# A change to a kernel

A Trainium2 kernel in raw Bass for eight cores. Each change is traced through the code before it is run; then its result is given, and at the end why.

## The inputs

From the reference program:

~~~python
D_MODEL = 1024
BATCH = 2
SEQ = 8192
DEPTH = 1
MEM_LEN = 256
CONV_CH = 512
CONV_WIDTH = 31
N_HEADS = 8
N_KV_HEADS = 2
HEAD_DIM = 64
GQ = N_HEADS // N_KV_HEADS
ATTN_W = N_HEADS * HEAD_DIM
KV_W = N_KV_HEADS * HEAD_DIM
WINDOW = 128
BLOCK = 128
D_MIX = CONV_CH + ATTN_W
D_IN = 2 * CONV_CH + ATTN_W + 2 * KV_W
MEM_HEADS = 4
MEM_HEAD_DIM = D_MODEL // MEM_HEADS
N_GROUPS = 4
EXPERTS_PER_GROUP = 4
N_EXPERTS = N_GROUPS * EXPERTS_PER_GROUP
TOP_K = 2
D_EXPERT = D_MODEL // 2
ALPHA = (2.0 * DEPTH) ** 0.25
BETA = (8.0 * DEPTH) ** -0.25
LN_EPS = 1e-5
kernel_name = 'hybrid_conformer_swa_sink_memory_hmoe'
def setup_inputs(seed: int = 0) -> dict:
    key = jax.random.key(seed)
    ks = jax.random.split(key, 26)
    L = DEPTH
    def nrm(k, shape, scale):
        return jax.random.normal(k, shape, jnp.float32) * scale
    return {
        'x': nrm(ks[0], (BATCH, SEQ, D_MODEL), 1.0),
        'mem': nrm(ks[1], (BATCH, MEM_LEN, D_MODEL), 1.0),
        'w_in': nrm(ks[2], (L, D_MODEL, D_IN), D_MODEL ** -0.5),
        'b_in': nrm(ks[3], (L, D_IN), 0.01),
        'w_dw': nrm(ks[4], (L, CONV_WIDTH, CONV_CH), CONV_WIDTH ** -0.5),
        'b_dw': nrm(ks[5], (L, CONV_CH), 0.01),
        'g_conv_norm': 1.0 + nrm(ks[6], (L, CONV_CH), 0.02),
        'b_conv_norm': nrm(ks[7], (L, CONV_CH), 0.01),
        'attn_sinks': nrm(ks[8], (L, N_HEADS), 0.5),
        'w_out': nrm(ks[9], (L, D_MIX, D_MODEL), BETA * D_MIX ** -0.5),
        'g_ln1': 1.0 + nrm(ks[10], (L, D_MODEL), 0.02),
        'b_ln1': nrm(ks[11], (L, D_MODEL), 0.01),
        'w_mq': nrm(ks[12], (L, D_MODEL, D_MODEL), D_MODEL ** -0.5),
        'w_mkv': nrm(ks[13], (L, D_MODEL, 2 * D_MODEL), D_MODEL ** -0.5),
        'w_mo': nrm(ks[14], (L, D_MODEL, D_MODEL), BETA * D_MODEL ** -0.5),
        'g_ln2': 1.0 + nrm(ks[15], (L, D_MODEL), 0.02),
        'b_ln2': nrm(ks[16], (L, D_MODEL), 0.01),
        'w_group': nrm(ks[17], (L, D_MODEL, N_GROUPS), D_MODEL ** -0.5),
        'b_group': nrm(ks[18], (L, N_GROUPS), 0.01),
        'w_router': nrm(ks[19], (L, N_GROUPS, D_MODEL, EXPERTS_PER_GROUP), D_MODEL ** -0.5),
        'b_router': nrm(ks[20], (L, N_GROUPS, EXPERTS_PER_GROUP), 0.01),
        'w_gate': nrm(ks[21], (L, N_EXPERTS, D_MODEL, D_EXPERT), D_MODEL ** -0.5),
        'w_up': nrm(ks[22], (L, N_EXPERTS, D_MODEL, D_EXPERT), D_MODEL ** -0.5),
        'w_down': nrm(ks[23], (L, N_EXPERTS, D_EXPERT, D_MODEL), BETA * D_EXPERT ** -0.5),
        'g_ln3': 1.0 + nrm(ks[24], (L, D_MODEL), 0.02),
        'b_ln3': nrm(ks[25], (L, D_MODEL), 0.01),
    }
~~~

## The kernel

This version passes the check below. Parts that the changes do not touch are left out, as marked.

~~~python
import numpy as np
from contextlib import ExitStack
import concourse.bass as bass
import concourse.mybir as mybir
from concourse.bass_utils import run_bass_kernel_spmd
F32, BF16 = mybir.dt.float32, mybir.dt.bfloat16
I32, U8, F16 = mybir.dt.int32, mybir.dt.uint8, mybir.dt.float16
ds = bass.ds
AF = mybir.ActivationFunctionType
ALU = mybir.AluOpType
AX = mybir.AxisListType
NCORES = 8
D = 1024
SEQ = 8192
TOK = 2048
NG = 4
GT = 512
HALO = 128
XW = HALO + TOK
ALPHA = 2.0 ** 0.25
EPS = 1e-5
NEG = -30000.0
NSEM = 100
# ... lines 24 to 29 stand in the diff
        self.ap = ap
        self.w = None
        self.r = {}
        self.dsem = None
        self.dcnt = 0
        self.name = name
class Eng:
    def __init__(self, name, sem):
        self.name = name
        self.sem = sem
        self.count = 0
        self.observed = {}
        self.ops = []
class Sched:
    def __init__(self, nc, stack):
# ... lines 45 to 48 left out
        self.engs = {}
        for n in ("pe", "act", "dve", "pool", "sp"):
            self.engs[n] = Eng(n, self.newsem("e_" + n))
        self.pending_dma = {}
        pool = list(self.sem_pool)
        with self.nc.Block() as block:
            @block.sync
            def _(h):
# ... lines 57 to 61 left out
    def _collect(self, e, reads, writes):
        deps = {}
        def add(tok, raw):
            if tok is None:
                return
            sem, val = tok
            if sem is e.sem:
                if e.name == "pe":
                    return
            k = sem.name if hasattr(sem, "name") else id(sem)
            k = id(sem)
            if e.observed.get(k, 0) >= val:
                return
            if k not in deps or deps[k][1] < val:
                deps[k] = (sem, val)
        for t in reads:
            add(t.w, True)
        for t in writes:
            add(t.w, False)
            for tok in t.r.values():
                add(tok, False)
        waits = list(deps.values())
        for sem, val in waits:
            e.observed[id(sem)] = val
        return waits
    def op(self, eng, fn, reads=(), writes=(), inc=True, attach=True):
        e = self.engs[eng]
        waits = self._collect(e, reads, writes)
        if inc:
            e.count += 1
            tok = (e.sem, e.count)
        else:
            tok = (e.sem, e.count + 1)
        for t in reads:
            t.r[id(e.sem)] = tok
        for t in writes:
            t.w = tok
            t.r = {}
        esem = e.sem
        can_attach = attach and eng in ("act", "dve", "pool")
        def emit(h):
            ws = list(waits)
            last = ws.pop() if (ws and can_attach) else None
            for sem, val in ws:
                h.wait_ge(sem, val)
            ins = fn(h)
            if last is not None:
                ins._wait_ge(last[0], last[1])
            if inc:
                ins.then_inc(esem, 1)
        e.ops.append(emit)
    def dma(self, queue, out_ap, in_ap, reads=(), writes=(), sem_tile=None, track=True, after=(),
            **kw):
# ... lines 115 to 121 stand in the diff
        st.dcnt += 1
        tok = (st.dsem, 16 * st.dcnt)
        for t in reads:
            t.r[id(st.dsem)] = tok
# ... lines 126 to 128 left out
        if track:
            self.pending_dma[id(st.dsem)] = tok
        dsem = st.dsem
        def emit(h):
            for sem, val in waits:
                h.wait_ge(sem, val)
            fn(h).then_inc(dsem, 16)
        e.ops.append(emit)
    def wait_all_dma(self, eng="sp"):
# ... lines 138 to 140 left out
        def emit(h):
            for sem, val in toks:
                h.wait_ge(sem, val)
        e.ops.append(emit)
    def flush(self):
        self.wait_all_dma("sp")
# ... lines 147 to 155 left out
def build_program():
# ... lines 157 to 159 left out
        return dt(name, list(shape), dtype, kind="ExternalInput").ap()
# ... lines 161 to 177 left out
    wexp = din("wexp", [16, 128, 12288])
# ... lines 179 to 183 left out
    x2b = dt("x2b", [TOK, D], BF16, kind="Internal").ap()
# ... lines 185 to 187 left out
    with ExitStack() as stack:
        S = Sched(nc, stack)
        ec = stack.enter_context
        def sb(name, shape, dtype, st=None):
            return (st or stack).enter_context(nc.sbuf_tensor(name, list(shape), dtype))
# ... lines 193 to 222 left out
        cst_t, dw_t, rc_t = T(name="consts"), T(name="dw"), T(name="rc")
# ... lines 224 to 226 left out
        for dst, src, t_ in plist:
            S.dma("sp", dst[:], src, writes=[], sem_tile=t_)
        for t_ in (par_t, dw_t, rc_t):
            t_.w = (t_.dsem, 16 * t_.dcnt)
        sinkexp = sb("sinkexp", [128, 4], F32)
        sinkexp_t = T(name="sinkexp")
        S.op("act", lambda h: h.activation(out=sinkexp[:], in_=par_sinks[:], func=AF.Exp),
# ... lines 234 to 250 stand in the diff
                          :, p * 4096:(p + 1) * 4096],
                      wexp[e, :, p * 4096:(p + 1) * 4096], after=after, writes=[], sem_tile=t_, track=False,
# ... lines 253 to 267 stand in the diff
        def colsl(c):
            return slice(c * 128, (c + 1) * 128)
        def layernorm(z_ap, z_t, nch, ones_ap, outs, tmp, ntok=GT, post=None):
            for c in range(nch):
                ln_pre(z_ap, z_t, c, tmp, ntok)
            ln_post(z_ap, z_t, nch, ones_ap, outs, tmp, ntok, post)
        def ln_pre(z_ap, z_t, c, tmp, ntok=GT, cast_eng="dve"):
            zb, zb_t, z2b, z2b_t = tmp[0:4]
            if cast_eng == "act":
                S.op("act", lambda h, c=c: h.activation(out=zb[:, c, :ntok], in_=z_ap(c), func=AF.Copy),
# ... lines 278 to 327 left out
            tt_ = sb(pfx + "tt", [128, 2, GT], F32, st)
            return (zb, [T() for _ in range(nch)], z2b, [T() for _ in range(nch)], rstd, T(), nmr, nmr_t,
                    msq, msq_t, tt_, [T() for _ in range(2)])
        with ExitStack() as st:
# ... lines 332 to 361 left out
            yc_t = [T() for _ in range(4)]
# ... lines 363 to 370 left out
            def load_kv(n):
                S.dma("pool", wkv[n % 2][:], w_mkv[:, n * 512:(n + 1) * 512].rearrange("(c p) m -> p c m", p=128),
                      writes=[wkv_t[n % 2]], sem_tile=wkv_t[n % 2])
            def mem_kv(n):
                w = wkv[n % 2]
                if n < 2:
                    for c in range(4):
                        pb, pb_t = bank()
# ... lines 379 to 384 left out
                else:
                    for mc in range(2):
                        pb, pb_t = bank()
# ... lines 388 to 397 left out
            def load_x(gi):
                src = xT[:, HALO + gi * GT: HALO + (gi + 1) * GT]
                S.dma("pool", xb[gi % 2][:, :, :], src.rearrange("(c p) t -> p c t", p=128), writes=[xb_t[gi % 2]],
                      sem_tile=xb_t[gi % 2])
            def load_win(n):
                S.dma("pool", win[:, :, n * 256:(n + 1) * 256],
                      w_in[:, n * 256:(n + 1) * 256].rearrange("(c p) m -> p c m", p=128), writes=[win_t[n]],
                      sem_tile=win_t[n])
# ... lines 406 to 451 left out
            S.dma("pool", xh[:], xT[:, 0:HALO].rearrange("(c p) t -> p c t", p=128), writes=[xh_t], sem_tile=xh_t)
            for n in (4, 5):
                load_win(n)
            S.dma("pool", cst[:], consts, writes=[cst_t], sem_tile=cst_t)
            S.dma("pool", msk[:], masks, writes=[msk_t], sem_tile=msk_t)
            build_diag(0)
            build_diag(1)
            for gi in range(NG):
# ... lines 460 to 471 left out
                if gi + 1 < NG:
                    load_x(gi + 1)
                if gi == 0:
                    S.dma("pool", memb[:], memT.rearrange("(c p) t -> p c t", p=128), writes=[memb_t],
                          sem_tile=memb_t)
                    load_kv(0)
                if gi < 3:
                    load_kv(gi + 1)
                else:
# ... lines 481 to 487 stand in the diff
                        build_diag(2 + j)
                kv(xb[buf], xb_t[buf], GT, 128, 1, kb_t, vb_t)
                for j in range(4):
                    pq, pq_t = bank()
                    proj((8 + j) * 128, xb[buf], xb_t[buf], 0, GT, pq, pq_t)
# ... lines 493 to 495 left out
                if gi == 0:
                    halo()
                g = gi
                gc = slice(g * GT, (g + 1) * GT)
                def conv_chunk(j):
                    pc, pc_t = bank()
                    for tap in range(31):
                        mm(pc[:, :], pc_t, diag[:, j * 31 + tap, :], hbuf[:, j, 2 + tap:2 + tap + GT],
                           [diag_t[j], hh_t[j], hb_t[j]], tap == 0, tap == 30)
                    S.op("act", lambda h, j=j, pc=pc: h.activation(
# ... lines 506 to 513 stand in the diff
                              lambda c, gc=gc: ymix[:, c, gc], lambda c, g=g: ymT[c][g])], lt)
                def scores(b):
                    bp = b % 2
                    first = (g == 0 and b == 0)
                    qv = qb[:, :, b * 128:(b + 1) * 128]
# ... lines 519 to 531 left out
                def pv(b):
# ... lines 533 to 535 left out
                    pl_, pl_t = bank()
                    n = 0
                    for kv in range(2):
                        for po in range(2):
                            idx = kv * 2 + po
                            slot = b + po
# ... lines 542 to 575 left out
        with ExitStack() as st:
# ... lines 577 to 580 left out
            for q4 in range(4):
                S.dma("pool", wmq[:, :, q4 * 256:(q4 + 1) * 256],
                      w_mq[:, q4 * 256:(q4 + 1) * 256].rearrange("(c p) m -> p c m", p=128),
                      writes=[wmq_t[q4]], sem_tile=wmq_t[q4])
            for hf in range(2):
                S.dma("pool", wmo[:, :, hf * 512:(hf + 1) * 512],
                      w_mo[:, hf * 512:(hf + 1) * 512].rearrange("(c p) m -> p c m", p=128),
                      writes=[wmo_t[hf]], sem_tile=wmo_t[hf])
            NXT = 12
            xt = sb("xt", [128, NXT, D], F32, st)
            xt_l = [T() for _ in range(NXT)]
            xt_t = [T() for _ in range(NXT)]
            xt_s = [T() for _ in range(4)]
            def load_xt(g):
                for q in range(4):
                    tt = 4 * g + q
                    S.dma("sp", xt[:, tt % NXT, :], xtok[tt * 128:(tt + 1) * 128, :], writes=[xt_t[tt % NXT]],
                          sem_tile=xt_l[tt % NXT])
            load_xt(0)
            lng = sb("lng", [128, 4, D], F32, st)
            lng_t = T()
            for i in range(4):
                S.dma("sp", lng[:, i, :], lnrow[:, i * D:(i + 1) * D].to_broadcast([128, D]), writes=[],
                      sem_tile=lng_t)
            wrt = sb("wrt", [128, 8, 20], F32, st)
            S.dma("sp", wrt[:], w_rt.rearrange("p (c n) -> p c n", c=8), writes=[], sem_tile=lng_t)
# ... lines 607 to 615 stand in the diff
            qm_t = [T() for _ in range(8)]
            pmb = sb("pmb", [128, 2, 2, GT], BF16, st)
            pm_t = [[T(), T()], [T(), T()]]
            rl = sb("rl", [128, 2, GT], F32, st)
            rl_t = [T(), T()]
# ... lines 621 to 623 left out
            lnst_t = [T() for _ in range(8)]
            def skew(n, stages):
                ns = len(stages)
                for step in range(n + ns - 1):
                    for s_ in reversed(range(ns)):
                        i = step - s_
                        if 0 <= i < n:
                            stages[s_](i)
            def ln_stages(g, gi):
                lb = 2 * gi
                def s_b(q):
                    m = lnst[:, lb + q, :]
                    t_ = lnst_t[lb + q]
                    S.op("act", lambda h: h.activation(out=m[:, 15:16], in_=m[:, 14:15], func=AF.Ln),
                         reads=[t_], writes=[t_])
                    S.op("act", lambda h: h.activation(out=m[:, 16:17], in_=m[:, 15:16], func=AF.Exp, scale=-0.5),
                         reads=[t_], writes=[t_])
                    S.op("dve", lambda h: h.scalar_tensor_tensor(out=m[:, 17:18], in0=m[:, 12:13], scalar=-1.0,
                                                                 in1=m[:, 16:17], op0=ALU.mult, op1=ALU.mult),
                         reads=[t_], writes=[t_])
                def s_c(q):
                    m = lnst[:, lb + q, :]
                    i = (4 * g + q) % NXT
                    S.op("act", lambda h: h.activation(out=xt[:, i, :], in_=xt[:, i, :], func=AF.Identity,
                                                       scale=m[:, 16:17], bias=m[:, 17:18]),
                         reads=[lnst_t[lb + q], xt_t[i]], writes=[xt_t[i]])
                def s_d(q):
                    i = (4 * g + q) % NXT
                    S.op("dve", lambda h: h.tensor_tensor(out=xt[:, i, :], in0=xt[:, i, :], in1=lng[:, gi, :],
                                                          op=ALU.mult),
                         reads=[lng_t, xt_t[i]], writes=[xt_t[i]])
# ... lines 655 to 662 stand in the diff
                i = tt % NXT
                for hf in range(2):
                    pb, pb_t = bank()
                    hs = slice(hf * 512, (hf + 1) * 512)
                    for k in range(8):
                        mm(pb[:, :], pb_t, lhs(k), wt(hf)[:, k, :], [wt_t[hf]] + rd(k), k == 0, k == 7)
                    S.op("dve", lambda h, pb=pb, hs=hs: h.scalar_tensor_tensor(
                        out=xt[:, i, hs], in0=xt[:, i, hs], scalar=ALPHA, in1=pb[:, :], op0=ALU.mult, op1=ALU.add),
                        reads=[pb_t, xt_t[i]], writes=[xt_t[i]])
                m = lnst[:, lb + q, :]
                for hf in range(2):
                    S.op("dve", lambda h, hf=hf: h.bn_stats(out=m[:, 6 * hf:6 * hf + 6],
                                                            in_=xt[:, i, hf * 512:(hf + 1) * 512]),
                         reads=[xt_t[i]], writes=[lnst_t[lb + q]])
                S.op("dve", lambda h: h.bn_aggr(out=m[:, 12:14], in_=m[:, 0:12]), reads=[lnst_t[lb + q]],
# ... lines 678 to 704 stand in the diff
                    for k in range(8):
                        mm(pb[:, :], pb_t, wmq[:, k, colsl(c)], x1T[:, k, :], [wmq_t[c // 2], x1T_t], k == 0, k == 7)
                    S.op("act", lambda h, c=c, pb=pb: h.activation(out=qm[:, c, :], in_=pb[:, :], func=AF.Copy),
                         reads=[pb_t], writes=[qm_t[c]])
            def s3(g):
# ... lines 710 to 719 left out
                def pvh(hd):
                    par = hd % 2
                    pl_, pl_t = bank()
# ... lines 723 to 728 left out
                    for dc in range(2):
# ... lines 730 to 733 left out
                        S.op("dve", lambda h, po_=po_, dc=dc: h.tensor_tensor(
                            out=qm[:, 2 * hd + dc, :], in0=po_[:, :], in1=rl[:, par, :], op=ALU.mult),
# ... lines 736 to 741 left out
            def s4(g):
                def s_a(q):
                    ln_a(g, q, 4, lambda k: qm[:, k, q * 128:(q + 1) * 128],
                         lambda hf: wmo[:, :, hf * 512:(hf + 1) * 512], wmo_t, lambda k: [qm_t[k]])
# ... lines 746 to 754 stand in the diff
            def router(g):
                for q in range(4):
                    tt = 4 * g + q
                    i = tt % NXT
                    b2 = q % 2
                    for hf in range(2):
                        pb, pb_t = bank()
                        for j in range(4):
                            k = hf * 4 + j
                            S.op("pe", lambda h, pb=pb, k=k, j=j, i=i: h.transpose(
                                out=pb[:, j * 128:(j + 1) * 128], in_=xt[:, i, k * 128:(k + 1) * 128],
                                identity=idf[:]),
                                reads=[xt_t[i], par_t], writes=[pb_t], inc=(j == 3))
                        S.op("act" if hf else "dve",
# ... lines 769 to 773 left out
                             reads=[pb_t], writes=[x2T_t[b2][hf]])
                    pb, pb_t = bank()
                    for k in range(8):
                        mm(pb[:, 0:20], pb_t, x2T[:, b2, k, :], wrt[:, k, :], [x2T_t[b2][k // 4], lng_t],
                           k == 0, k == 7)
                    S.op("dve", lambda h, pb=pb, tt=tt: h.tensor_tensor(out=lg[:, tt, :], in0=pb[:, 0:20],
                                                                        in1=par_brt[:, :], op=ALU.add),
                         reads=[pb_t, rc_t], writes=[lg_t])
                    if g == 0:
                        tl = 4 * (NG - 1) + q
# ... lines 784 to 790 stand in the diff
            def run4(g):
                s_a, fin = s4(g)
                skew(4, [s_a] + ln_stages(g, 2) + [fin])
            run1(0)
            tr1(0)
# ... lines 796 to 801 stand in the diff
                    router(g - 1)
                run4(g)
# ... lines 804 to 822 stand in the diff
                S.dma("sp", lng3[:, i, :], lnrow[:, (4 + i) * D:(5 + i) * D].to_broadcast([128, D]), writes=[],
                      sem_tile=lng3_t)
            lng3_t.w = (lng3_t.dsem, 16 * lng3_t.dcnt)
            i48 = rc[:, 0:48]
# ... lines 827 to 831 left out
            ones48 = rc[:, 512:560]
            R = sb("R", [128, 16, 48], F32, st)
# ... lines 834 to 845 left out
            tr = R[:, :, 23]
# ... lines 847 to 886 left out
            QI = sb("QI", [128, 256], I32, st)
            Q_t = T()
            def qop(eng, fn, reads=(), writes=()):
                S.op(eng, fn, reads=[Q_t, rc_t] + list(reads), writes=[Q_t] + list(writes))
# ... lines 891 to 899 left out
            nbi = QI[:, 0:16]
            posi = sb("posi", [128, 32], I32, st)
            posi_t = T()
            pli = QI[:, 16:48]
            pbi = QI[:, 48:80]
            qop("dve", lambda h: h.tensor_tensor_scan(C, smask, to[:, 0:256], 0.0, op0=ALU.mult, op1=ALU.add),
                reads=[to_t])
            qop("dve", lambda h: h.tensor_tensor(out=pf, in0=C, in1=rk[:, 0:256], op=ALU.add), reads=[rk_t])
            qop("dve", lambda h: h.tensor_tensor(out=pf, in0=pf, in1=to[:, 0:256], op=ALU.subtract), reads=[to_t])
# ... lines 909 to 914 stand in the diff
            qop("dve", lambda h: h.scalar_tensor_tensor(
                out=pf.rearrange("p (e t) -> p e t", t=16), in0=bexc.unsqueeze(2).to_broadcast([128, 16, 16]),
                scalar=128.0, in1=pf.rearrange("p (e t) -> p e t", t=16), op0=ALU.mult, op1=ALU.add))
            for c in range(2):
                qop("dve", lambda h, c=c: h.tensor_tensor(out=pt2, in0=pf, in1=M12[:, c, :], op=ALU.mult),
                    reads=[R_t])
                qop("dve", lambda h, c=c: h.tensor_reduce(out=posf[:, 16 * c:16 * c + 16],
                                                          in_=pt2.rearrange("p (e t) -> p t e", t=16),
                                                          axis=AX.X, op=ALU.add))
            qop("dve", lambda h: h.tensor_copy(out=posi[:], in_=posf), writes=[posi_t])
            qop("dve", lambda h: h.tensor_scalar(pli, posi[:], 127, None, op0=ALU.bitwise_and), reads=[posi_t])
            qop("dve", lambda h: h.tensor_scalar(pbi, posi[:], 7, None, op0=ALU.arith_shift_right), reads=[posi_t])
# ... lines 927 to 931 left out
            S.op("dve", lambda h: h.tensor_tensor(out=Am[:], in0=i48.unsqueeze(1).to_broadcast([128, 32, 48]),
                                                  in1=pbf.unsqueeze(2).to_broadcast([128, 32, 48]),
                                                  op=ALU.is_equal), reads=[Q_t, rc_t], writes=[Am_t])
            S.op("dve", lambda h: h.tensor_tensor(out=Am[:], in0=Am[:],
                                                  in1=tval.unsqueeze(2).to_broadcast([128, 32, 48]),
                                                  op=ALU.mult), reads=[Am_t, rc_t], writes=[Am_t])
            S.op("dve", lambda h: h.tensor_tensor(out=Bm[:], in0=i128.unsqueeze(1).to_broadcast([128, 32, 128]),
                                                  in1=plf.unsqueeze(2).to_broadcast([128, 32, 128]),
                                                  op=ALU.is_equal), reads=[Q_t, rc_t], writes=[Bm_t])
            ix, ix_t = banks[2]
            for i in range(32):
                S.op("pe", lambda h, i=i: h.matmul(ix[:, 0:48], lhsT=Bm[:, i, :], rhs=Am[:, i, :], start=i == 0,
                                                   stop=i == 31), reads=[Am_t, Bm_t], writes=[ix_t], inc=(i == 31))
            idx = sb("idx", [128, 48], I32, st)
# ... lines 946 to 952 stand in the diff
            tab_t = T()
# ... lines 954 to 997 stand in the diff
                S.dmaf("pool", lambda h: h.indirect_dma_start(
                    out=xg[:, b % 3, :], out_offset=None, in_=x2b[:, :],
                    in_offset=bass.IndirectOffsetOnAxis(ap=idx[:, b:b + 1], axis=0)),
                    reads=[idx_t] + x2b_t, writes=[xg_t[b % 3]], sem_tile=xg_t[b % 3])
            xgT = sb("xgT", [128, 2, 8, 128], BF16, st)
            xgT_t = [T(), T()]
# ... lines 1004 to 1008 left out
            hT_t = [T(), T()]
# ... lines 1010 to 1012 left out
            Y_t = [T() for _ in range(3)]
# ... lines 1014 to 1017 left out
            def tx(b):
                pb, pb_t = banks[4]
                pv_ = pb[:, :].bitcast(BF16)
                i = b % 2
                for k in range(8):
                    S.op("pe", lambda h, k=k: h.transpose(out=pv_[:, k * 128:(k + 1) * 128],
                                                          in_=xg[:, b % 3, k * 128:(k + 1) * 128], identity=ident_b),
                         reads=[xg_t[b % 3], cst_t], writes=[pb_t], inc=(k == 7))
                S.op("act", lambda h: h.activation(out=xgT[:, i, :, :].rearrange("p a b -> p (a b)"), in_=pv_[:, :],
                                                   func=AF.Copy),
                     reads=[pb_t], writes=[xgT_t[i]])
            def gu(b, half):
                i = b % 2
                pb, pb_t = banks[2 * i + half]
# ... lines 1032 to 1038 stand in the diff
                else:
                    S.op("dve", lambda h: h.tensor_tensor(out=hx[:, i, :], in0=sgm[:, i, :], in1=pb[:, :],
                                                          op=ALU.mult),
                         reads=[sgm_t[i], pb_t], writes=[hx_t[i]])
            def ht(b):
                i = b % 2
                pb, pb_t = banks[5]
                pv_ = pb[:, :].bitcast(BF16)
                for k in range(4):
                    S.op("pe", lambda h, k=k: h.transpose(out=pv_[:, k * 128:(k + 1) * 128],
                                                          in_=hx[:, i, k * 128:(k + 1) * 128], identity=ident_b),
                         reads=[hx_t[i], cst_t], writes=[pb_t], inc=(k == 3))
                S.op("dve", lambda h: h.tensor_copy(out=hT[:, i, :], in_=pv_[:, 0:512]),
                     reads=[pb_t], writes=[hT_t[i]])
            def dn(b):
                i = b % 2
                for hf in range(2):
                    pb, pb_t = banks[6 + hf]
                    for fc in range(4):
# ... lines 1058 to 1074 stand in the diff
            tx(0)
            for b in range(NBLK + 1):
                if b < NBLK:
                    gu(b, 0)
                if b >= 1:
                    reg_w(b - 1, 16, 24)
                    ht(b - 1)
                if b < NBLK:
                    gu(b, 1)
                    if b + 1 < NBLK:
                        reg_w(b + 1, 0, 16)
                        tx(b + 1)
                        if b + 3 < NBLK:
# ... lines 1088 to 1096 stand in the diff
            zf = sb("zf", [128, NF, D], F32, st)
            zf_l = [T() for _ in range(NF)]
            zf_s = [T() for _ in range(NF)]
            zf_t = [T() for _ in range(NF)]
            fst = sb("fst", [128, NF, 20], F32, st)
            fst_t = [T() for _ in range(NF)]
            dg = sb("dg", [128, 32], F32, st)
            rop("dve", lambda h: h.tensor_reduce(out=gsum, in_=gd, axis=AX.X, op=ALU.add))
            rop("dve", lambda h: h.reciprocal(out=gp, in_=gsum))
            rop("dve", lambda h: h.tensor_tensor(out=d21, in0=m2, in1=m1, op=ALU.subtract))
            rop("act", lambda h: h.activation(out=d21, in_=d21, func=AF.Exp))
            rop("dve", lambda h: h.tensor_scalar(s1v, d21, 1.0, None, op0=ALU.add))
            rop("dve", lambda h: h.reciprocal(out=s1v, in_=s1v))
            rop("dve", lambda h: h.tensor_tensor(out=s2v, in0=d21, in1=s1v, op=ALU.mult))
            rop("dve", lambda h: h.tensor_tensor(out=s1v, in0=s1v, in1=gp, op=ALU.mult))
            rop("dve", lambda h: h.tensor_tensor(out=s2v, in0=s2v, in1=gp, op=ALU.mult))
            def f_a(t):
                i = t % NF
                S.dma("sp", zf[:, i, :], x2f[t * 128:(t + 1) * 128, :], reads=x2f_t, writes=[zf_t[i]],
                      sem_tile=zf_l[i])
                for c in range(2):
# ... lines 1118 to 1124 stand in the diff
                                                   scale=s1v[:, t:t + 1]),
                     reads=[R_t, y12_t[0][i]], writes=[y12_t[0][i]])
                S.op("dve", lambda h: h.scalar_tensor_tensor(out=zf[:, i, :], in0=zf[:, i, :], scalar=ALPHA,
                                                             in1=y12[:, 0, i, :], op0=ALU.mult, op1=ALU.add),
                     reads=[y12_t[0][i], zf_t[i]], writes=[zf_t[i]])
                S.op("dve", lambda h: h.scalar_tensor_tensor(out=zf[:, i, :], in0=y12[:, 1, i, :],
                                                             scalar=s2v[:, t:t + 1],
                                                             in1=zf[:, i, :], op0=ALU.mult, op1=ALU.add),
                     reads=[y12_t[1][i], zf_t[i], R_t], writes=[zf_t[i]])
# ... lines 1134 to 1154 left out
            def f_d(t):
# ... lines 1156 to 1162 left out
                S.dma("sp", outp[t * 128:(t + 1) * 128, :], zf[:, i, :], reads=[zf_t[i]], writes=[],
                      sem_tile=zf_s[i])
# ... lines 1165 to 1179 left out
def prepare_inputs(inp):
# ... lines 1181 to 1202 left out
    wexp = np.empty((16, 128, 12288), np.float32)
# ... lines 1204 to 1223 left out
    on = np.ones((128, 128), np.float32)
# ... lines 1225 to 1262 left out
~~~

## The check

Each version is built for the chip and then run in the instruction-level simulator with its race detector on. The run must end, and the outputs must be finite and agree with the reference within bounds. A version can fail by a data race, a semaphore race, a deadlock, NaN or inf, wrong values, a read of memory that it has not written, or a refusal by the build. The simulator fills memory that was never written with NaN and refuses most reads of bytes that still belong to an earlier tile.

## Change 1, to the kernel above

~~~diff
--- before.py
+++ after.py
@@ -24,6 +24,7 @@
 NRING = 4
 NBLK = 47
 EXPB = 24576
+DIRECT = 4
 class T:
     __slots__ = ("ap", "w", "r", "dsem", "dcnt", "name", "wsame")
     def __init__(self, ap=None, name=""):
@@ -115,7 +116,7 @@
         self.dmaf(queue, lambda h: h.dma_start(out=out_ap, in_=in_ap, **kw), reads, writes, sem_tile, track, after)
     def dmaf(self, queue, fn, reads=(), writes=(), sem_tile=None, track=True, after=()):
         e = self.engs[queue]
-        waits = self._collect(e, list(reads) + list(after), writes)
+        waits = self._collect(e, list(reads), list(writes) + list(after))
         st = sem_tile
         if st.dsem is None:
             st.dsem = self.newsem("d")
@@ -234,17 +235,17 @@
              reads=[par_t], writes=[sinkexp_t])
         lg = sb("lg", [128, 16, 20], F32)
         lg_t = T(name="lg")
-        x2b_t = [T(), T()]
+        x2b_t = [T() for _ in range(4)]
         x2f_t = [T() for _ in range(4)]
         wbf_t = [T(name=f"wbf{i}") for i in range(4)]
         staged = {"n": 0}
         def stage(n, after=()):
             for _ in range(n):
                 i = staged["n"]
-                if i == 48:
+                if i == 18:
                     return
                 staged["n"] = i + 1
-                e, p = i // 3, i % 3
+                e, p = DIRECT + 2 * (i // 3), i % 3
                 t_ = wbf_t[i % 4]
                 S.dma("pool",
                       wbf[e * 128 * 12288:(e + 1) * 128 * 12288].rearrange("(p f) -> p f", p=128)[
@@ -253,15 +254,22 @@
                       max_dma_last_dim=8192)
                 t_.w = (t_.dsem, 16 * t_.dcnt)
         mid = ec(ExitStack())
+        RB = (nc.sbuf_base + 31) // 32 * 32
+        z8 = nc.alloc_sbuf_tensor_at("sb8", [128, NRING * EXPB], U8, offset=RB)
         ymix = sb("ymix", [128, 8, TOK], BF16, mid)
         ymT = [[T(name=f"ym{c}_{g}") for g in range(NG)] for c in range(8)]
+        xb = [sb("xb0", [128, 8, GT], BF16, mid)]
+        wkv = [sb("wkv0", [128, 8, 512], BF16, mid)]
         kmT = sb("kmT", [128, 8, 256], BF16, mid)
         kmT_t = T()
         vm = sb("vm", [128, 2, D], BF16, mid)
-        xb = [sb("xb0", [128, 8, GT], BF16, mid)]
-        wkv = [sb("wkv0", [128, 8, 512], BF16, mid)]
+        vm_t = T()
         xb_t = [T() for _ in range(2)]
         wkv_t = [T() for _ in range(2)]
+        pl_t = [T() for _ in range(NRING)]
+        def preload(r, busy=()):
+            S.dma("pool", z8[:, r * EXPB:(r + 1) * EXPB].bitcast(BF16), wexp[r], writes=[pl_t[r]] + list(busy),
+                  sem_tile=pl_t[r], max_dma_last_dim=8192)
         wout = [wkv[0], xb[0]]
         wout_t = [wkv_t[0], xb_t[0]]
         vm_t = T()
@@ -481,7 +489,7 @@
                     for hf in range(2):
                         S.dma("pool", wout[hf][:], w_out[:, hf * 512:(hf + 1) * 512].rearrange(
                             "(c p) m -> p c m", p=128), writes=[wout_t[hf]], sem_tile=wout_t[hf])
-                stage(1 if gi == 0 else 2)
+                stage(0 if gi == 0 else 1)
                 for j in range(4):
                     glu(j, xb[buf], xb_t[buf], 0, GT, 32, hb_t[j])
                     if gi == 0 and j < 2:
@@ -506,8 +514,7 @@
                         out=yc[:, j, :], in_=pc[:, :], func=AF.Identity, bias=par_cpar[:, j:j + 1]),
                         reads=[pc_t, par_t], writes=[yc_t[j]])
                     ln_pre(lambda c: yc[:, c, :], lambda c: yc_t[c], j, lt)
-                    if j < 3:
-                        stage(1, [yc_t[j]])
+                    stage(1, [yc_t[j]])
                 def conv_ln():
                     ln_post(lambda c: yc[:, c, :], lambda c: yc_t[c], 4, ones512,
                             [(AF.Silu, lambda c: par_cpar[:, 4 + c:5 + c], lambda c: par_cpar[:, 8 + c:9 + c], [],
@@ -607,9 +614,9 @@
             lng_t.w = (lng_t.dsem, 16 * lng_t.dcnt)
             load_xt(1)
             load_xt(2)
-            xbf = sb("xbf", [128, 2, D], BF16, st)
-            xbf_t = [T(), T()]
-            xbf_s = [T(), T()]
+            xbf = sb("xbf", [128, 7, D], BF16, st)
+            xbf_t = [T() for _ in range(8)]
+            xbf_s = [T() for _ in range(8)]
             x1T = sb("x1T", [128, 8, GT], BF16, st)
             x1T_t = T()
             qm = sb("qm", [128, 8, GT], BF16, st)
@@ -655,8 +662,6 @@
                     S.op("pool", lambda h: h.tensor_tensor(out=xt[:, i, :], in0=xt[:, i, :], in1=lng[:, gi + 1, :],
                                                            op=ALU.add),
                          reads=[lng_t, xt_t[i]], writes=[xt_t[i]])
-                    if g > 0 or gi > 0:
-                        stage(1)
                 return [s_b, s_c, s_d]
             def ln_a(g, q, lb, lhs, wt, wt_t, rd):
                 tt = 4 * g + q
@@ -678,27 +683,26 @@
                      writes=[lnst_t[lb + q]])
                 S.op("dve", lambda h: h.tensor_scalar(m[:, 14:15], m[:, 13:14], EPS, None, op0=ALU.add),
                      reads=[lnst_t[lb + q]], writes=[lnst_t[lb + q]])
-            def cast_x(g, q):
+            def cast_x(g, q, c):
                 i = (4 * g + q) % NXT
-                S.op("act", lambda h: h.activation(out=xbf[:, q % 2, :], in_=xt[:, i, :], func=AF.Copy),
-                     reads=[xt_t[i]], writes=[xbf_t[q % 2]])
+                S.op("act", lambda h: h.activation(out=xbf[:, c + q % (4 if c == 0 else 3), :], in_=xt[:, i, :], func=AF.Copy),
+                     reads=[xt_t[i]], writes=[xbf_t[c + q % (4 if c == 0 else 3)]])
             def s1(g):
                 def s_a(q):
                     c0 = (4 * g + q) * 128
                     ln_a(g, q, 0, lambda k: ymix[:, k, c0:c0 + 128], lambda hf: wout[hf], wout_t, lambda k: [ymT[k][g]])
-                def fin(q):
-                    cast_x(g, q)
+                def tr(q):
                     pb, pb_t = bank()
                     pv_ = pb[:, :].bitcast(BF16)
                     for k in range(8):
                         S.op("pe", lambda h, k=k: h.transpose(out=pv_[:, k * 128:(k + 1) * 128],
-                                                              in_=xbf[:, q % 2, k * 128:(k + 1) * 128],
+                                                              in_=xbf[:, q, k * 128:(k + 1) * 128],
                                                               identity=ident_b),
-                             reads=[xbf_t[q % 2], cst_t], writes=[pb_t], inc=(k == 7))
+                             reads=[xbf_t[q], cst_t], writes=[pb_t], inc=(k == 7))
                     S.op("dve", lambda h: h.tensor_copy(out=x1T[:, :, q * 128:(q + 1) * 128],
                                                         in_=pv_.rearrange("p (k t) -> p k t", k=8)),
                          reads=[pb_t], writes=[x1T_t])
-                return s_a, fin
+                return s_a, tr
             def s2(g):
                 for c in range(8):
                     pb, pb_t = bank()
@@ -746,9 +750,9 @@
                 def fin(q):
                     tt = 4 * g + q
                     i = tt % NXT
-                    cast_x(g, q)
-                    S.dma("sp", x2b[tt * 128:(tt + 1) * 128, :], xbf[:, q % 2, :], reads=[xbf_t[q % 2]],
-                          writes=[x2b_t[q % 2]], sem_tile=xbf_s[q % 2])
+                    cast_x(g, q, 4)
+                    S.dma("sp", x2b[tt * 128:(tt + 1) * 128, :], xbf[:, 4 + q % 3, :], reads=[xbf_t[4 + q % 3]],
+                          writes=[x2b_t[q]], sem_tile=xbf_s[4 + q % 3])
                     S.dma("sp", x2f[tt * 128:(tt + 1) * 128, :], xt[:, i, :], reads=[xt_t[i]],
                           writes=[x2f_t[q]], sem_tile=xt_s[q])
                 return s_a, fin
@@ -784,7 +788,7 @@
                         S.dma("sp", xt[:, tl % NXT, :], xtok[tl * 128:(tl + 1) * 128, :], writes=[xt_t[tl % NXT]],
                               sem_tile=xt_l[tl % NXT])
             def run1(g):
-                skew(4, [s1(g)[0]] + ln_stages(g, 0))
+                skew(4, [s1(g)[0]] + ln_stages(g, 0) + [lambda q: cast_x(g, q, 0)])
             def tr1(g):
                 for q in range(4):
                     s1(g)[1](q)
@@ -796,6 +800,10 @@
             for g in range(NG):
                 if g + 1 < NG:
                     run1(g + 1)
+                if g == 2:
+                    busy = [t_ for c in range(8) for t_ in ymT[c]] + xb_t[:1] + wkv_t[:1]
+                    preload(0, busy)
+                    preload(1, busy)
                 s2(g)
                 s3(g)
                 if g > 0:
@@ -804,19 +812,15 @@
                 if g + 1 < NG:
                     tr1(g + 1)
             router(NG - 1)
-            stage(48)
+            stage(18)
             S.flush()
         mid.close()
         with ExitStack() as st:
-            RB = (nc.sbuf_base + 31) // 32 * 32
             ring = sb("ring", [128, NRING, 12288], BF16, st)
-            z8 = nc.alloc_sbuf_tensor_at("sb8", [128, NRING * EXPB], U8, offset=RB)
-            wl_t = [T() for _ in range(NRING)]
             wsrc = wbf.bitcast(U8)
-            for r in range(NRING):
-                S.dma("sp", z8[:, r * EXPB:(r + 1) * EXPB],
-                      wsrc[r * 128 * EXPB:(r + 1) * 128 * EXPB].rearrange("(p f) -> p f", p=128),
-                      reads=wbf_t, writes=[wl_t[r]], sem_tile=wl_t[r])
+            wdir = wexp.rearrange("e p f -> (e p f)").bitcast(U8)
+            preload(2)
+            preload(3)
             lng3 = sb("lng3", [128, 2, D], F32, st)
             lng3_t = T()
             for i in range(2):
@@ -909,6 +913,7 @@
             ne = C.rearrange("p (e t) -> p e t", t=16)[:, :, 15]
             qop("dve", lambda h: h.tensor_scalar(nbi, ne, 127.0, None, op0=ALU.add))
             qop("dve", lambda h: h.tensor_scalar(nbi, nbi, 7, None, op0=ALU.arith_shift_right))
+            qop("dve", lambda h: h.tensor_scalar(nbi, nbi, 1, None, op0=ALU.max))
             qop("dve", lambda h: h.tensor_copy(out=nbf, in_=nbi))
             qop("dve", lambda h: h.tensor_tensor_scan(binc, ones48[:, 0:16], nbf, 0.0, op0=ALU.mult, op1=ALU.add))
             qop("dve", lambda h: h.tensor_tensor(out=bexc, in0=binc, in1=nbf, op=ALU.subtract))
@@ -946,7 +951,7 @@
             idx_t = T()
             S.op("dve", lambda h: h.tensor_copy(out=idx[:], in_=ix[:, 0:48]), reads=[ix_t], writes=[idx_t])
             V = sb("V", [1, 1152], F32, st)
-            VI = sb("VI", [1, 64], I32, st)
+            VI = sb("VI", [1, 96], I32, st)
             V_t = T()
             tabW = sb("tabW", [1, 48, 24], I32, st)
             tabL = sb("tabL", [1, 48, 4], I32, st)
@@ -954,44 +959,59 @@
             def vop(fn, writes=()):
                 S.op("dve", fn, reads=[V_t, Q_t, rc_t], writes=[V_t] + list(writes))
             cmp = V[:, 0:768].rearrange("p (b e) -> p b e", e=16)
-            Ev, chg, rks, slf, of1 = (V[:, 768 + 48 * j:816 + 48 * j] for j in range(5))
+            Ev, chg, xn, slf, of1, vld = (V[:, 768 + 48 * j:816 + 48 * j] for j in range(6))
             vop(lambda h: h.tensor_tensor(out=cmp, in0=i48[0:1, :].unsqueeze(2).to_broadcast([1, 48, 16]),
                                           in1=binc[0:1, :].unsqueeze(1).to_broadcast([1, 48, 16]), op=ALU.is_ge))
             vop(lambda h: h.tensor_reduce(out=Ev, in_=cmp, axis=AX.X, op=ALU.add))
             vop(lambda h: h.tensor_scalar(Ev, Ev, 15.0, None, op0=ALU.min))
-            vop(lambda h: h.memset(chg[:, 0:1], 1.0))
-            vop(lambda h: h.tensor_tensor(out=chg[:, 1:48], in0=Ev[:, 1:48], in1=Ev[:, 0:47], op=ALU.not_equal))
-            vop(lambda h: h.tensor_tensor_scan(rks, ones48[0:1, :], chg, 0.0, op0=ALU.mult, op1=ALU.add))
-            vop(lambda h: h.tensor_scalar(VI[:, 0:48], rks, -1.0, None, op0=ALU.add))
+            vop(lambda h: h.tensor_copy(out=VI[:, 0:48], in_=Ev))
             vop(lambda h: h.tensor_scalar(VI[:, 0:48], VI[:, 0:48], NRING - 1, None, op0=ALU.bitwise_and))
             vop(lambda h: h.tensor_scalar(slf, VI[:, 0:48], float(EXPB), float(RB), op0=ALU.mult, op1=ALU.add))
             vop(lambda h: h.tensor_tensor(out=tabW[:], in0=slf.unsqueeze(2).to_broadcast([1, 48, 24]),
                                           in1=koff[0:1, :].unsqueeze(1).to_broadcast([1, 48, 24]), op=ALU.add),
                 writes=[tab_t])
-            vop(lambda h: h.scalar_tensor_tensor(out=of1, in0=rks, scalar=-1.0, in1=Ev, op0=ALU.add,
-                                                 op1=ALU.is_equal))
-            vop(lambda h: h.scalar_tensor_tensor(out=of1, in0=Ev, scalar=float(NRING), in1=of1, op0=ALU.is_lt,
-                                                 op1=ALU.mult))
-            vop(lambda h: h.tensor_tensor(out=of1, in0=chg, in1=of1, op=ALU.mult))
-            vop(lambda h: h.tensor_tensor(out=chg, in0=chg, in1=of1, op=ALU.subtract))
-            vop(lambda h: h.scalar_tensor_tensor(out=of1, in0=Ev, scalar=float(128 * EXPB), in1=chg,
-                                                 op0=ALU.mult, op1=ALU.mult))
-            vop(lambda h: h.scalar_tensor_tensor(out=tabL[:, :, 0], in0=chg, scalar=-1.0, in1=of1,
-                                                 op0=ALU.add, op1=ALU.add), writes=[tab_t])
-            vop(lambda h: h.tensor_copy(out=tabL[:, :, 1], in_=slf), writes=[tab_t])
+            vop(lambda h: h.memset(chg[:, 0:1], 0.0))
+            vop(lambda h: h.tensor_tensor(out=chg[:, 1:48], in0=Ev[:, 1:48], in1=Ev[:, 0:47], op=ALU.not_equal))
+            vop(lambda h: h.tensor_scalar(xn, Ev, float(NRING - 1), None, op0=ALU.add))
+            vop(lambda h: h.scalar_tensor_tensor(out=vld, in0=xn, scalar=15.0, in1=chg, op0=ALU.is_le, op1=ALU.mult))
+            vop(lambda h: h.tensor_copy(out=VI[:, 0:48], in_=xn))
+            vop(lambda h: h.tensor_scalar(VI[:, 48:96], VI[:, 0:48], NRING - 1, None, op0=ALU.bitwise_and))
+            vop(lambda h: h.tensor_scalar(tabL[:, :, 0], VI[:, 48:96], float(EXPB), float(RB), op0=ALU.mult, op1=ALU.add),
+                writes=[tab_t])
+            vop(lambda h: h.tensor_scalar(VI[:, 48:96], VI[:, 0:48], 1, None, op0=ALU.bitwise_and))
+            vop(lambda h: h.tensor_tensor(out=slf, in0=VI[:, 48:96], in1=vld, op=ALU.mult))
+            vop(lambda h: h.tensor_tensor(out=vld, in0=vld, in1=slf, op=ALU.subtract))
+            for col, sel_, size in ((1, vld, 128 * EXPB), (2, slf, 256 * EXPB)):
+                vop(lambda h, sel_=sel_, size=size: h.scalar_tensor_tensor(
+                    out=of1, in0=xn, scalar=float(size), in1=sel_, op0=ALU.mult, op1=ALU.mult))
+                vop(lambda h, sel_=sel_, col=col: h.scalar_tensor_tensor(
+                    out=tabL[:, :, col], in0=sel_, scalar=-1.0, in1=of1, op0=ALU.add, op1=ALU.add), writes=[tab_t])
             pregs = [[nc.tensor.alloc_register(f"w{s_}_{k}") for k in range(24)] for s_ in range(2)]
             prv = [[bass.RuntimeValue.of_register_unchecked(r, min_val=RB, max_val=RB + NRING * EXPB - 1024, guaranteed_mod_val=0,
                                                             out_of_modulus=32) for r in rs] for rs in pregs]
+            def dyn(r, hi):
+                return bass.RuntimeValue.of_register_unchecked(r, min_val=0, max_val=hi, guaranteed_mod_val=0,
+                                                               out_of_modulus=1024)
+            def slot(r):
+                v = bass.RuntimeValue.of_register_unchecked(r, min_val=RB, max_val=RB + (NRING - 1) * EXPB,
+                                                            guaranteed_mod_val=0, out_of_modulus=32)
+                return z8[:, ds(v - RB, EXPB)]
             lregs = [nc.sync.alloc_register(f"l{i}") for i in range(2)]
-            loff = bass.RuntimeValue.of_register_unchecked(lregs[0], min_val=0, max_val=15 * 128 * EXPB,
-                                                           guaranteed_mod_val=0, out_of_modulus=1024)
-            ldst = bass.RuntimeValue.of_register_unchecked(lregs[1], min_val=RB, max_val=RB + (NRING - 1) * EXPB,
-                                                           guaranteed_mod_val=0, out_of_modulus=32)
+            dregs = [nc.gpsimd.alloc_register(f"d{i}") for i in range(3)]
+            src_s = wsrc[ds(dyn(lregs[1], 15 * 128 * EXPB), 128 * EXPB)].rearrange("(p f) -> p f", p=128)
+            src_d = wdir[ds(dyn(dregs[2], 15 * 256 * EXPB), 256 * EXPB)].rearrange("(p f) -> p f", p=128).bitcast(F32)
+            dst_s, dst_d = slot(lregs[0]), slot(dregs[0]).bitcast(BF16)
+            ls_t = [T() for _ in range(4)]
+            ld_t = [T() for _ in range(4)]
             def load_w(b):
                 S.op("sp", lambda h: h.reg_load(lregs, tabL[0:1, b, 0:2]), reads=[tab_t], inc=False)
-                S.dma("sp", z8[:, ds(ldst - RB, EXPB)], wsrc[ds(loff, 128 * EXPB)].rearrange("(p f) -> p f", p=128),
-                      reads=wbf_t, writes=wl_t if b < NRING else [wl_t[b % NRING]], sem_tile=wl_t[b % NRING],
+                S.dma("sp", dst_s, src_s, reads=wbf_t, writes=[ls_t[b % 4]], sem_tile=ls_t[b % 4],
                       bounds_check="skip_entire_dma")
+                S.op("pool", lambda h: h.reg_load(dregs, tabL[0:1, b, 0:3]), reads=[tab_t], inc=False)
+                S.dma("pool", dst_d, src_d, writes=[ld_t[b % 4]], sem_tile=ld_t[b % 4],
+                      bounds_check="skip_entire_dma", max_dma_last_dim=8192)
+            def w_deps(b):
+                return pl_t[:b + 1] if b < 4 else [ls_t[(b - 3) % 4], ld_t[(b - 3) % 4]]
             xg = sb("xg", [128, 3, D], BF16, st)
             xg_t = [T() for _ in range(3)]
             def gather_x(b):
@@ -1032,7 +1052,7 @@
                 for k in range(8):
                     S.op("pe", lambda h, k=k, pb=pb, half=half: h.matmul(
                         pb[:, :], lhsT=xgT[:, i, k, :], rhs=wv(b, 8 * half + k), start=k == 0, stop=k == 7),
-                        reads=[xgT_t[i], wl_t[b % NRING]], writes=[pb_t], inc=(k == 7))
+                        reads=[xgT_t[i]] + w_deps(b), writes=[pb_t], inc=(k == 7))
                 if half == 0:
                     S.op("act", lambda h: h.activation(out=sgm[:, i, :], in_=pb[:, :], func=AF.Silu),
                          reads=[pb_t], writes=[sgm_t[i]])
@@ -1058,17 +1078,17 @@
                         S.op("pe", lambda h, fc=fc, pb=pb, hf=hf: h.matmul(
                             pb[:, :], lhsT=hT[:, i, fc * 128:(fc + 1) * 128], rhs=wv(b, 16 + 2 * fc + hf),
                             start=fc == 0, stop=fc == 3),
-                            reads=[hT_t[i], wl_t[b % NRING]], writes=[pb_t], inc=(fc == 3))
+                            reads=[hT_t[i]] + w_deps(b), writes=[pb_t], inc=(fc == 3))
                     if hf == 0:
                         S.op("act", lambda h, pb=pb: h.activation(out=yb[:, b % 3, 0:512], in_=pb[:, :], func=AF.Copy),
                              reads=[pb_t], writes=[yb_t[b % 3][0]])
                     else:
                         S.op("dve", lambda h, pb=pb: h.tensor_copy(out=yb[:, b % 3, 512:1024], in_=pb[:, :]),
                              reads=[pb_t], writes=[yb_t[b % 3][1]])
+                if 1 <= b + 1 <= NBLK - 4:
+                    load_w(b + 1)
                 S.dma("sp", Yd[b * 128:(b + 1) * 128, :], yb[:, b % 3, :], reads=yb_t[b % 3], writes=[Y_t[b % 3]],
                       sem_tile=yb_s[b % 3])
-            for b in range(NRING):
-                load_w(b)
             for b in range(3):
                 gather_x(b)
             reg_w(0, 0, 16)
@@ -1088,9 +1108,9 @@
                             gather_x(b + 3)
                 if b >= 1:
                     dn(b - 1)
-                    if b - 1 + NRING < NBLK:
-                        load_w(b - 1 + NRING)
             NF = 6
+            y_free = [T()]
+            y_free[0].r = {id(S.engs["pe"].sem): (S.engs["pe"].sem, S.engs["pe"].count)}
             y12 = ring[:, 0:2, :].rearrange("p a b -> p (a b)").bitcast(F32)[:, 0:2 * NF * D].rearrange(
                 "p (c i d) -> p c i d", c=2, i=NF)
             y12_t = [[T() for _ in range(NF)] for _ in range(2)]
@@ -1118,7 +1138,8 @@
                     S.dmaf("pool", lambda h, c=c: h.indirect_dma_start(
                         out=y12[:, c, i, :], out_offset=None, in_=Yd[:, :],
                         in_offset=bass.IndirectOffsetOnAxis(ap=posi[:, 16 * c + t:16 * c + t + 1], axis=0)),
-                        reads=[posi_t] + Y_t, writes=[y12_t[c][i]] + wl_t, sem_tile=y12_t[c][i])
+                        reads=[posi_t] + Y_t, writes=[y12_t[c][i]], after=y_free if t == 0 and c == 0 else (),
+                        sem_tile=y12_t[c][i])
             def f_b(t):
                 i = t % NF
                 S.op("act", lambda h: h.activation(out=y12[:, 0, i, :], in_=y12[:, 0, i, :], func=AF.Copy,
~~~

### Trace

1. Hunks in order.
 - `DIRECT = 4` is added. `dmaf` passes `after` to `_collect` as writes, so the readers of an `after` tile are waited for too.
 - `x2b_t` grows to 4 tiles. `stage` ends at 18 and takes `e = DIRECT + 2 * (i // 3)`.
 - `RB` and `z8` move to the start of `mid`; `xb0` and `wkv0` move before `kmT`; `pl_t` and `preload` are new.
 - Stage calls change in phase 1 and go from phase 2.
 - `xbf` goes from 2 to 7 slots. `cast_x` takes `c`, `fin` becomes `tr`, and the cast moves into `run1`.
 - `preload(0)` and `preload(1)` run at g == 2. `preload(2)` and `preload(3)` replace the ring loads.
 - `nbi` gets a max with 1. `VI` grows to 96; `tabL` now has columns slot, staged offset and direct offset.
 - `load_w` issues one DMA on sp (`ls_t`) and one on pool (`ld_t`). `w_deps` replaces `wl_t`, and the calls move into `dn`.
 - `y_free` replaces `wl_t` in the final gather.

2. Staging. i runs 0..17, so e = 4, 6, 8, 10, 12, 14, three parts each. Phase 1 makes 4 conv calls for each of 4 groups plus 3, 19 in all, and `stage(18)` closes any rest. `t_.w` is the full total of each semaphore, and the reader names all of `wbf_t`, so no partial count is accepted. Experts 5, 7, ..., 15 are never staged; step 6 checks that nobody reads them from `wbf`.

3. Does `preload(0)` or `preload(1)` hit live bytes? From the base of `mid`: `ymix` 8*2048*2 = 32768, `xb0` 8192, `wkv0` 8192, together 49152 = 2 * 24576. Slots 0 and 1 cover just these, assuming the placed allocation leaves the base unmoved, which no printed line settles. `kmT` and `vm`, still read by `s3(2)` and `s3(3)`, lie above. At g == 2, `run1(3)` has been emitted, the last reader of `ymix` and `wout`. `busy` holds all `ymT` and both `wout_t` tiles, so the DMA waits for those PE reads. `preload(1)` also waits for `preload(0)` through `busy`, which costs time only. Slots 2 and 3 are written after `S.flush()`. Closed for order.

4. `xbf`. `run1(g+1)` casts into slots 0..3 and `tr1(g+1)` reads them; `run4(g)` in between uses slots 4..6. q = 3 takes slot 4 again. Its cast waits for the q = 0 store through `xbf_t[4].r`, so the shared `xbf_s[4]` never has two DMAs in flight. The SBUF growth is 10240 bytes; the sizes of `lnst`, the constants and others are in left-out lines, so the total cannot be formed.

5. Block count. With k non-empty experts the total is at most floor((4096 + 127k)/128) + 16 - k, which is 47 for k = 16, 15 and 1. `NBLK = 47` holds, and every expert 0..15 now has a block, in order.

6. The table. `Ev` is the expert of a block, its slot `Ev & 3`. On a change at b ≥ 1, `xn = Ev + 3` goes to slot `xn & 3`, the slot of expert Ev - 1, whose last block is b - 1. Odd `xn` goes to column 2 and even to column 1, which matches the staging. Offsets: 15 * 256 * 24576 = 94371840 = 45 * 2^21, exact in fp32. A deselected entry gives 0 - 1 + 0 = -1, the skip value the earlier table used. `V` needs 768 + 6*48 = 1056 of 1152. Register order is slot, staged, direct, as `src_s` and `src_d` use it. Closed.

7. Are the weights present before the matmul reads them? Block b ≥ 4 waits for `ls_t[(b - 3) % 4]` and the matching `ld_t`, that is load b-3. Its expert is three changes later than the load's block, so its load has index at most b-3; earlier loads were waited for by earlier blocks. The last load is 43, and block 46 waits for it. Blocks 0..3 use at most experts 0..3 and wait for `pl_t[:b + 1]`. Closed.

8. The other direction: does a load wait until PE has finished the old expert? `load_w(b)` stands in `dn(b - 1)` after its matmuls and must wait for them. Its waits come from `writes=[ls_t[b % 4]]` and `[ld_t[b % 4]]`.
 - Middle trip b = 20: block 19 read `ls_t[16 % 4]` = `ls_t[0]`, and load 20 writes `ls_t[0]`. The PE token of `dn(19)` is collected. Ordered.
 - First steady trip b = 5: block 4 read `ls_t[1]`, load 5 writes `ls_t[1]`. Ordered.
 - b = 1..4: blocks 0..3 took `pl_t[:b + 1]` in `w_deps`, so their PE tokens sit on `pl_t` only. `ls_t[1]`, `ls_t[2]`, `ls_t[3]` and `ls_t[0]` have no reader and no writer. `load_w` does not name `pl_t`. No PE wait is collected.

9. Does something else on the queue order those four? On sp, `load_w(1)` waits only for `tab_t` and `wbf_t`. `load_w(2)` follows the `Yd` store of block 0 on sp; that store waits for `yb_t[0]`, hence for `dn(0)`. It is still one block short: the slot freed at a change at b = 2 is read by `dn(1)`, through `wv(b, 16 + 2 * fc + hf)`. Likewise `load_w(3)` is behind `dn(1)` while `dn(2)` still reads, and `load_w(4)` behind `dn(2)` while `dn(3)` reads. On pool, `gather_x(b + 3)` waits for the transposes that read `xg`, which are earlier than those matmuls. The Trainium skill (DMA page) leaves ordering to semaphore waits before the dependent issue; its overview calls the engines parallel unless a semaphore stands between them. Nothing stands here.

10. Is one of the four loads ever real? Expert 0 gets n0 blocks, and the change to expert 1 is at b = n0. The mean is 4096/16 = 256 rows an expert. n0 in 1..4 means at most 512 of a core's 2048 tokens choose expert 0, which random inputs across eight cores give. At b = n0, `xn = 4` is even, so sp writes expert 4 from `wbf` into slot 0. For n0 = 2, the down weights of expert 0 are being read by `dn(1)` while sp may already write bytes 0..24575 of `z8`. That is an unordered write against a PE read of the same SBUF bytes. For n0 = 1 even `gu(0)` is exposed.

11. Remaining. `y_free` carries the final PE count, and the first gather of `f_a` waits for it; the others follow on pool. PE waited for every load, so slots 0 and 1 are quiet. `ls_t[b % 4]` is reused by load b+4 only after its own earlier token. Every wait points to an earlier-emitted operation, so no cycle appears. Whether the builder accepts the register-addressed casting DMA on pool is not shown.

12. Forecast. The fault ranked first is the missing PE wait of `load_w(1)` to `load_w(4)`: the readers of blocks 0..3 are recorded on `pl_t`, while the loads consult `ls_t` and `ld_t`. It is unordered on every schedule where expert 0 ends within four blocks. Wrong or mixed weights would be the consequence, but the race detector should name it before any comparison. A space or builder refusal is possible but unsupported by a printed line.

Verdict before the run: it fails with a data race (chance of passing: 7 in 100).

### Result

The version failed with a data race.

~~~text
RaceCondition: Single-core race (core 0)
READ(sb8_158) without proper synchronization with prior op WRITE(sb8_158) that updates s67 to 16, but this READ only waited on s67 >= 0. The prior op is SDMA packets on HWDGE queue of SP (qSPDynamicHW) engines 0,1,2,3,4,5,6,7,8,9,10,11,12,13,14,15 (#66 on engine 0).
Prior Instruction I-8527 :  SP DMACopy out=[dt.uint8@sb8_158_set:R[SP_l0][[98304, 128], [1, 24576]], R64[SP_bcreg0_lo:SP_bcreg0_hi]] in=[dt.uint8@wbf_set:R[SP_l1][[24576, 128], [1, 24576]], R64[SP_bcreg0_lo:SP_bcreg0_hi]] queue=qSPDynamicHW mode=Copy oob_is_err=False cce_op=AluOpType.bypass single_packet=False ant_dge_precooked=True  update:S[s67]+=16
Current Instruction I-5603 :  PE Matmult out=[dt.float32@ps6_set:[[512, 128], [1, 512]]] in=[dt.bfloat16@sb8_158_set:R[PE_w0_16][[49152, 128], [1, 512]], dt.bfloat16@hT_set:[[1024, 128], [1, 128]]] start_tensor_calc=True stop_tensor_calc=False tile_size=(128, 128) tile_position=(0, 0) 
~~~

## Trying a fix

Step 8 found it. I-8527 is the sp DMA of `load_w`; s67, likely of an `ls_t` tile, reaches 16. I-5603 reads through `w0_16` into ps6: `dn`, likely of an even block. Loads 1 to 4 on both queues must collect `pl_t`'s readers.

~~~diff
--- before.py
+++ after.py
@@ -1006,8 +1006,8 @@
             def load_w(b):
                 S.op("sp", lambda h: h.reg_load(lregs, tabL[0:1, b, 0:2]), reads=[tab_t], inc=False)
-                S.dma("sp", dst_s, src_s, reads=wbf_t, writes=[ls_t[b % 4]], sem_tile=ls_t[b % 4],
+                S.dma("sp", dst_s, src_s, reads=wbf_t, writes=[ls_t[b % 4]], after=pl_t, sem_tile=ls_t[b % 4],
                       bounds_check="skip_entire_dma")
                 S.op("pool", lambda h: h.reg_load(dregs, tabL[0:1, b, 0:3]), reads=[tab_t], inc=False)
-                S.dma("pool", dst_d, src_d, writes=[ld_t[b % 4]], sem_tile=ld_t[b % 4],
+                S.dma("pool", dst_d, src_d, writes=[ld_t[b % 4]], after=pl_t, sem_tile=ld_t[b % 4],
                       bounds_check="skip_entire_dma", max_dma_last_dim=8192)
             def w_deps(b):
~~~

`after` collects readers, so loads 1 to 4 on sp and pool wait for the last matmul of `dn(b - 1)` and for the preloads. From load 5 on, the readers on `ls_t` and `ld_t` already give that order, and the added tokens have been observed. The awaited matmuls are emitted earlier and need no later load, so no cycle appears. No space or semaphore is added. A later fault in the direct loads or the final gather remains possible. Chance of passing: 82 in 100.

The patched version passed the check.

The passing run bears out the patch; the patched version was not run on a chip. Both loads now wait for the `dn(b - 1)` matmuls. Naming all of `pl_t` over-orders: load 1 on each queue also waits for the preloads of slots 2 and 3, and the later loads on that queue follow it. "must collect `pl_t`'s readers" is too strong: the order behind the `dn(b - 1)` matmuls is needed, not that route. The even block was inferred through left-out `reg_w` lines; the `hT` operand, printed without an offset, fits `i` = 0. No run tested either edit alone.

## Why change 1 failed

The rule comes from the code: `_collect` waits only for the tokens held by the tiles it is given, so a load that overwrites a slot has to name a tile whose tokens cover the slot's last reader, unless an earlier wait on its queue already covers that reader.

Before the change one set of tiles did both jobs: the matmuls of block b read `wl_t[b % NRING]`, and the load emitted after `dn(b)` wrote that same tile.

A chip could read mixed weights: by the Trainium skill's architecture page the engines synchronize only through semaphores.

The trace in hindsight. Step 8 decided it, and step 9 showed that neither queue makes up the wait; both hold.

Step 1 says too much where it has the stage calls go from phase 2: the closing call stays there as `stage(18)`, as step 2 notes.

Step 10's worked case, n0 = 2, is `load_w(2)` against `dn(1)`; the reported w0 registers more likely name an even block, covered by its n0 = 1 remark or by n0 = 3. Its claim about the router's counts is a guess, as is step 3's unmoved allocation base; step 2's count of 19 relies on conv calls in left-out lines.

The patched version's pass settles, for this check, that the space suffices and that the builder accepts the casting pool load, and it speaks for the unmoved base. No second fault was reported.

To carry over. When a buffer's loads move to new tracking tiles, check on every trip, the first ones included, that every reader of the old bytes is ordered before the overwriting load: covered by a token on a tile which that load names, or by an earlier wait on its queue.
